# A change to a kernel

A Trainium2 kernel in raw Bass. Each change is traced through the code before it is run; then its result is given, and at the end why.

## The inputs

From the reference program:

~~~python
D_MODEL = 2048
BATCH = 1
SEQ = 512
DEPTH = 2
ROPE_THETA = 10000.0
ROPE_DIM = 64
Q_BLOCK = 128
NORM_EPS = 1e-6
NEG_INF = -1e30
DA_HEADS = 4
DA_QK_DIM = 64
DA_V_DIM = 128
DA_WIDTH = DA_HEADS * DA_V_DIM
DA_SUBLN_EPS = 1e-5
SW_HEADS = 16
SW_KV_HEADS = 2
SW_HEAD_DIM = 64
SW_WINDOW = 128
SW_WIDTH = SW_HEADS * SW_HEAD_DIM
SW_KV_WIDTH = SW_KV_HEADS * SW_HEAD_DIM
MLA_HEADS = 4
MLA_NOPE_DIM = 128
MLA_ROPE_DIM = 64
MLA_V_DIM = 128
MLA_Q_RANK = 512
MLA_KV_RANK = 512
MLA_WIDTH = MLA_HEADS * MLA_V_DIM
D_MIX = DA_WIDTH + SW_WIDTH + MLA_WIDTH
IN_SPLITS = (
    2 * DA_HEADS * DA_QK_DIM, 2 * DA_HEADS * DA_QK_DIM, DA_WIDTH, DA_WIDTH,
    SW_WIDTH, SW_KV_WIDTH, SW_KV_WIDTH, SW_WIDTH,
    MLA_Q_RANK, MLA_KV_RANK, MLA_ROPE_DIM, MLA_WIDTH,
)
D_IN = 5952
DEPTH_2 = 1
D_MIX_2 = D_MODEL
POOL_WIDTH = D_MIX_2 // 2
SSM_WIDTH = D_MIX_2 - POOL_WIDTH
POOL_WINDOWS = (2, 4, 8, 16)
N_POOL_GROUPS = len(POOL_WINDOWS)
POOL_GROUP = POOL_WIDTH // N_POOL_GROUPS
def setup_inputs(seed=0):
    out = dict(first_inputs(seed))
    for name, value in second_inputs(seed + 1).items():
        if name != "x":
            out[name + "_2"] = value
    return out
def setup_inputs(seed=0):
    import zlib
    import numpy as np
    out = dict(_drawn_inputs(seed))
    spreads = {}
    factors = {'diff_subln_w': 2.817,
     'sink_logits': 4.522,
     'mla_q_norm_w': 8.0,
     'mla_kv_norm_w': 8.0,
     'norm_gain_2': 8.0,
     'pool_scale_2': 23.295,
     'a_re_2': 64.0,
     'a_im_2': 62.968,
     'log_dt_2': 64.0,
     'b_re_2': 64.0,
     'b_im_2': 64.0,
     'c_re_2': 64.0,
     'c_im_2': 64.0,
     'final_gain_2': 7.711,
     'p_2': 8.0,
     'w_ple_2': 8.0,
     'w_ple_gate_2': 8.0}
    for name, (base, spread) in spreads.items():
        noise = np.random.default_rng([zlib.crc32(name.encode()), seed]).standard_normal(out[name].shape)
        drawn = base * np.exp(spread * noise) if base else spread * noise
        out[name] = __import__('jax').numpy.asarray(drawn.astype(out[name].dtype))
    for name, factor in factors.items():
        out[name] = (out[name] * factor).astype(out[name].dtype)
    return out
~~~

## The kernel

This version passes the check below. Parts that the changes do not touch are left out, as marked.

~~~python
from contextlib import ExitStack
import numpy as np
import concourse.bass as bass
from concourse import mybir
F32 = mybir.dt.float32
F32R = mybir.dt.float32r
BF16 = mybir.dt.bfloat16
I32 = mybir.dt.int32
ALU = mybir.AluOpType
ACT = mybir.ActivationFunctionType
AX = mybir.AxisListType.X
P = 128
T = 512
TT = T // P
D = 2048
KT = D // P
LAYERS = 2
# ... lines 18 to 118 left out
        self.eng, self.sem, self.n, self.i, self.per = eng, sem, 0, None, 0
    def link(self, ins):
        ins.then_inc(self.sem, 1)
        self.n += 1
        self.eng.wait_ge(self.sem, self.n if self.i is None else self.i * self.per + self.n)
# ... lines 124 to 134 left out
def build_program(nc, x, positions, w_in, w_uq, w_ukv, w_out, p_2, w_in_2, w_pool_2, w_glu_2, w_out_2, w_ple_2,
                  w_ple_gate_2, params, ssm_params, consts, out):
    at, UNITS, ROUNDS = plan_units()
    with ExitStack() as ctx:
        def sb(name, shape, dt=F32):
            return ctx.enter_context(nc.sbuf_tensor(name, shape, dt))
        def sem(name):
            return ctx.enter_context(nc.semaphore(name))
        act_hi = sb("act_hi", [P, KT, T], F32R)
        act_lo = sb("act_lo", [P, KT, T], F32R)
        with nc.sbuf_tensor("tiles_r", [P, KT, T], F32R) as tiles_r:
            pass
        tiles = sb("tiles", [P, KT, T])
        w_raw = sb("w_raw", [P, RING, UK, UC])
        w_hi = sb("w_hi", [P, RING, UK, UC], F32R)
        w_lo = sb("w_lo", [P, RING, UK, UC], F32R)
        with nc.sbuf_tensor("gates_b", [P, 8, T], F32) as gates_b:
            pass
        sub_hi = sb("sub_hi", [P, 4, T], F32R)
        sub_lo = sb("sub_lo", [P, 4, T], F32R)
        with nc.sbuf_tensor("att_r", [P, 9216], F32R) as att_r:
            pass
        att = sb("att", [P, 9216])
        cos_t = sb("cos_t", [P, T])
# ... lines 159 to 164 stand in the diff
        col = sb("col", [P, 240])
        small = sb("small", [P, 64])
        tiles_flat = tiles[:, :, :].rearrange("p k n -> p (k n)")
        ident, perm = cst[:, 0:128], cst[:, 452:580]
        band = cst[:, 128:384]
        pos_i, angle, turns = att[:, 8192:8704].bitcast(I32), att[:, 8192:8704], att[:, 8704:9216]
        prob = [att[:, 0:1024], att[:, 1024:2048], att[:, 8192:9216]]
        prob_t = att[:, 2048:4096].rearrange("p (b n) -> p b n", b=2)
        k_dup = att[:, 4096:5120].rearrange("p (g n) -> p g n", g=2)
        v_b = att[:, 5120:5632].rearrange("p (t n) -> p t n", t=4)
        k_b = att[:, 5632:6144]
        gate = att[:, 6144:7168].rearrange("p (f n) -> p f n", f=2)
        tanh_g = att[:, 7168:8192].rearrange("p (f n) -> p f n", f=2)
        sq = att[:, 8192:9216].rearrange("p (f n) -> p f n", f=2)
        rstd_lat = sq[:, 1]
        rot = [att[:, T * b:T * b + T] for b in range(4)]
        wide = att[:, 0:8192].rearrange("p (k n) -> p k n", k=KT)
# ... lines 182 to 192 left out
        b_st = att[:, 0:2048].rearrange("p (k r n) -> p k r n", k=8, r=2)
        c_st = att[:, 2048:4096].rearrange("p (k r n) -> p k r n", k=8, r=2)
        cs_sn = [(att[:, 4096:4608], att[:, 4608:5120]), (cos_t[:], sin_t[:])]
        s_buf = [(att[:, 5120:5632], att[:, 5632:6144]), (att[:, 7168:7680], att[:, 7680:8192])]
        z_re, z_im = att[:, 6144:6656], att[:, 6656:7168]
        chunk_no = cst[:, 452:452 + CHUNKS]
        gate_raw = att[:, 8192:9216].rearrange("p (f n) -> p f n", f=2)
        gate2, tanh2 = att[:, 8192:8704], att[:, 8704:9216]
        p_feat = att[:, 8192:9216].rearrange("p (k n) -> p k n", k=2)
        ab_st = tiles_flat[:, 0:2048].rearrange("p (k r n) -> p k r n", k=8, r=2)
        ca_st = tiles_flat[:, 2048:4096].rearrange("p (k r n) -> p k r n", k=8, r=2)
        cb_st = cst[:, 128:384].rearrange("p (k n) -> p k n", k=8)
        gates_p = att[:, 4096:8192].rearrange("p (k n) -> p k n", k=8)
        tanh_s = [cos_t, sin_t]
        gates_s = att[:, 0:4096].rearrange("p (k n) -> p k n", k=8)
        wide_flat = att[:, 0:8192]
        scol = sb("scol", [P, 7, 32])
        def qk_high(k):
            return sub_hi[:, k] if k < 4 else sub_lo[:, k - 4]
        def wide_slot(w, slot):
            return w[:, slot].rearrange("p k n -> p (k n)").rearrange("p (k n) -> p k n", k=2)
        v_feat = att[:, 3072:3584]
        q_stack = att_r[:, 4096:6144].rearrange("p (h n) -> p h n", h=4)
        KR_HI, KR_LO = 11, 8
        def own_rows(h):
            return slice(64 * (h % 2), 64 * (h % 2) + 64)
        NOPE_AT = {1: 1, 4: 2, 7: 3}
        def other_rows(h):
            return own_rows(h + 1)
        SSM_AT = 4096
        b_raw = att[:, SSM_AT:SSM_AT + 1024].rearrange("p (r k c) -> p r k c", r=2, k=32)
        c_raw = att[:, SSM_AT + 1024:SSM_AT + 3072].rearrange("p (r k d n) -> p r k d n", r=2, k=8, d=2)
        pole_in = sin_t[:, 0:POLE_COLS].rearrange("p (r k) -> p r k", r=3)
        pole_tmp = cos_t[:, 0:160].rearrange("p (r k) -> p r k", r=5)
        bd = tiles_flat[:, 0:2048].rearrange("p (r k n) -> p r k n", r=2, k=8)
        lre, ang, sn, tmp, den = (pole_tmp[:, k] for k in range(5))
        half_sin, f_hi, f_lo, q_re, q_im, n_re, n_im = (scol[:, k] for k in range(7))
        are, aim, mag = pole_in[:, 0], pole_in[:, 1], lre
        STEPS = 16
        def units_by(m):
            return 4 + 2 * (m + 1)
        gemm_ps = ctx.enter_context(nc.psum_tensor("gemm_ps", [P, 2, T], F32))
        s_ps = ctx.enter_context(nc.psum_tensor("s_ps", [P, 2, T], F32))
        to_ps = ctx.enter_context(nc.psum_tensor("to_ps", [P, 4, T], F32))
        t_ps, o_ps = to_ps[:, 0:2], to_ps[:, 2:4]
        a_scores = [s_ps[:, :, :], to_ps[:, 1:3]]
# ... lines 239 to 258 left out
        lat_in, lat_hi, lat_ready = sem("lat_in"), sem("lat_hi"), sem("lat_ready")
        rope_mm, roped = sem("rope_mm"), sem("roped")
        c_rope_hi, c_rope_ready = sem("c_rope_hi"), sem("c_rope_ready")
        c_nope_hi, c_nope_ready = sem("c_nope_hi"), sem("c_nope_ready")
        rot_in = [sem(f"rot_in{b}") for b in range(4)]
        gate_tanh, gate_done, gate_out = sem("gate_tanh"), sem("gate_done"), sem("gate_out")
        gates_in, x_back, x_out = sem("gates_in"), sem("x_back"), [sem(f"x_out{c}") for c in range(3)]
        xnew = sem("xnew")
        scores, shifted, maxed, exped, normed = (sem(k) for k in ("scores", "shifted", "maxed", "exped", "normed"))
        p_tp, p_copied, pv_done, o_taken = (sem(k) for k in ("p_tp", "p_copied", "pv_done", "o_taken"))
        kv_dup = sem("kv_dup")
        kv_taken, v_tp, v_in = sem("kv_taken"), sem("v_tp"), sem("v_in")
        ple_taken = sem("ple_taken")
# ... lines 272 to 277 stand in the diff
        ahead_mm, ahead_taken, ahead_out, ahead_back = (sem(k) for k in (
            "ahead_mm", "ahead_taken", "ahead_out", "ahead_back"))
        poles_in, ssm_in, ssm_tp, ssm_tpc = sem("poles_in"), sem("ssm_in"), sem("ssm_tp"), sem("ssm_tpc")
        ssm_exp, ssm_e0 = sem("ssm_exp"), sem("ssm_e0")
        turns_done, ang_done, trig_done, bu_done = (sem(k) for k in (
            "turns_done", "ang_done", "trig_done", "bu_done"))
        state_done, ssm_y = sem("state_done"), sem("ssm_y")
        gelu_y, gelu_sq, gelu_in, gelu_tanh, gelu_done = (sem(k) for k in (
            "gelu_y", "gelu_sq", "gelu_in", "gelu_tanh", "gelu_done"))
        g_ready, gates_back, gates_scaled = sem("g_ready"), sem("gates_back"), sem("gates_scaled")
        pool_ready, pool_hi, pool_split = sem("pool_ready"), sem("pool_hi"), sem("pool_split")
        pool_in = sem("pool_in")
        p_in, pt_hi, pt_ready = sem("p_in"), sem("pt_hi"), sem("pt_ready")
# ... lines 291 to 337 left out
        def _(sp):
# ... lines 339 to 365 left out
            for l in range(LAYERS):
# ... lines 367 to 371 left out
                for j in range(4):
                    slot_free(u0 + j)
                    for half in range(2):
                        load(None, j, w_raw[:, j, :, half * 64:half * 64 + 64],
# ... lines 376 to 445 left out
            def glu_load(r):
                for j in range(2):
                    u = u0 + glu_unit(r, j)
                    slot_free(u)
                    for half in range(2):
                        c = r * 128 + 1024 - half * 1024
                        load(None, u % RING, w_raw[:, u % RING, :, half * 128:half * 128 + 128],
# ... lines 453 to 482 left out
            for l in range(LAYERS):
                for c in range(2):
                    for f in range(2):
                        sp.dma_start(wide[:, 8 + 4 * l + 2 * c + f].rearrange("p (k n) -> p k n", k=2),
# ... lines 487 to 500 left out
        def _(pool):
            pool.nop().then_inc(wlo_done, RING)
            with pool.Fori(0, UNITS // RING) as i:
                for s in range(RING):
                    for half in range(2):
                        k = slice(2 * half, 2 * half + 2)
                        pool.wait_ge(whi_done, i * (2 * RING) + (2 * s + half + 1))
                        ins = pool.tensor_tensor(w_lo[:, s, k], w_raw[:, s, k], w_hi[:, s, k].bitcast(F32), ALU.subtract)
# ... lines 509 to 513 left out
        def _(act):
            own = Chain(act, act_own)
            split_to = [0]
            def split_one(u, slot, turn):
                act.wait_ge(raw_in[slot], turn * 32 + 32)
                act.wait_ge(mm_done, u * 2 + 2)
                for k in range(0, UK, 2):
                    act.copy(w_hi[:, slot, k:k + 2], w_raw[:, slot, k:k + 2]).then_inc(whi_done, 1)
# ... lines 522 to 562 left out
            def exp_step(l, br, m):
# ... lines 564 to 576 left out
                else:
                    nk = (qb + 1) * 128
                    for c in range(2 if br == "A" else 1):
                        src = s_ps[:, n % 2, 0:nk] if br == "C" else a_scores[n % 2][:, c, 0:nk]
# ... lines 581 to 584 left out
            def pt_step(l, br, m):
# ... lines 586 to 590 left out
                if br == "B":
                    v = t_ps[:, :, :].rearrange("p a (s k q) -> p (a s) k q", s=2, k=2)
                    o = prob_t[:, b, :].rearrange("p (a k q) -> p a k q", a=4, k=2)
                    if qb:
                        act.copy(prob_t[:, b, :], t_ps[:, :, :].rearrange("p a n -> p (a n)")).then_inc(p_copied, 1)
                    else:
                        act.copy(o[:, :, 1], v[:, :, 1]).then_inc(p_copied, 1)
                else:
                    nk = (qb + 1) * 128
                    act.copy(prob_t[:, b, 0:nk], t_ps[:, 0, 0:nk]).then_inc(p_copied, 1)
# ... lines 601 to 608 left out
            def nope_split(l, h):
                act.wait_ge(mm_done, unit_end(("ukv", l), 4))
                act.wait_ge(c_rope_ready, 5 * l + 1)
                act.copy(sub_hi[:, h], tiles[:, 12 + h]).then_inc(c_nope_hi, 1)
                act.copy(sub_lo[:, h], tiles[:, h]).then_inc(c_nope_hi, 1)
            def qk_split(l, i):
# ... lines 615 to 617 left out
                act.copy(qk_high(ROPE_A[i]), tiles[:, ROPE_A[i]]).then_inc(qk_hi, 1)
# ... lines 619 to 648 left out
            def raw_out(key, first, pairs_out):
                for r in range(pairs_out):
                    for f in range(2):
                        act.wait_ge(mm_done, unit_end(key, 6 + r) + f + 1)
                        act.copy(tiles[:, first + 2 * r + f], (gemm_ps, s_ps)[r][:, f, :]).then_inc(bank_taken[f], 1)
# ... lines 654 to 660 left out
            def split_x0(c):
# ... lines 662 to 664 left out
                for kt in range(4 * c, 4 * c + 4):
                    act.activation(act_hi[:, kt], tiles[:, kt], ACT.Copy, scale=C("pre", kt)).then_inc(hi_done, 1)
                    act.activation(wide[:, kt], tiles[:, kt], ACT.Square).then_inc(sq_done, 1)
# ... lines 668 to 686 left out
            for l in range(LAYERS):
                through(("ckv", l), 4)
                root(f"cq{l}")
                for kt in range(4):
# ... lines 691 to 693 left out
                    act.copy(sub_hi[:, kt], tiles[:, 4 + kt]).then_inc(lat_hi, 1)
# ... lines 695 to 703 left out
                for kt in range(4):
                    act.wait_ge(lat_in, 8 * l + 4 + kt + 1)
                    act.wait_ge(mm_done, unit_end(("uq", l), 4))
                    act.copy(sub_hi[:, kt], tiles[:, kt]).then_inc(lat_hi, 1)
# ... lines 708 to 714 left out
                for h in range(2):
                    act.copy(q_stack[own_rows(h), h], tiles[own_rows(h), 9]).then_inc(c_rope_hi, 1)
                through(("ukv", l), 2)
                act.wait_ge(roped, l * ROPE_N + ROPES["C"] + 3)
                act.copy(tiles_r[:, KR_HI], tiles[:, 8]).then_inc(c_rope_hi, 1)
                for h in range(2, 4):
                    act.copy(q_stack[own_rows(h), h], tiles[own_rows(h), 10]).then_inc(c_rope_hi, 1)
                through(("ukv", l), 4)
                attention(l, "C", ("bg0", l), g + 2)
                through(("av", l), 2)
                for i in range(4):
                    qk_split(l, i)
                through(("av", l), 6)
                for i in range(4, 7):
                    qk_split(l, i)
                through(("av", l), 8)
                attention(l, "A", ("cg", l), g + 4)
# ... lines 732 to 737 stand in the diff
                through(("bq", l), 12)
                attention(l, "B", ("ag", l), g + 6)
                act.wait_ge(pv_done, ATT_ITEMS * (l + 1))
                act.wait_ge(gate_done, 2 * (g + 8))
                act.wait_ge(normed, ATT_ITEMS * (l + 1))
                act.wait_ge(p_copied, ATT_ITEMS * (l + 1))
                act.wait_ge(y_ready, Y_GATED * (l + 1))
                if l:
                    for s in x_out:
                        act.wait_ge(s, 16 * l)
                act.dma_start(wide, x_dram[:, :, :] if l else x).then_inc(x_back, 16)
                act.dma_start(gates_b[:, 4:6, :], p_2[:, :, :]).then_inc(ahead_in, 16)
                act.dma_start(gates_b[:, 6:8, :], w_ple_2[0].rearrange("(k p) f -> p k f", p=P)
# ... lines 751 to 764 left out
                for i in range(4):
                    act.copy(sub_hi[:, i], gates_b[:, 4 + i]).then_inc(ahead_hi, 1)
# ... lines 767 to 774 left out
                def ahead_take(c):
                    act.wait_ge(ahead_mm, 4 * l + 2 * c + 2)
                    for f in range(2):
                        act.copy(gates_b[:, 2 + 4 * f:4 + 4 * f, 256 * c:256 * c + 256],
                                 (s_ps, t_ps)[c][:, f, :].rearrange("p (k n) -> p k n", k=2)).then_inc(ahead_taken, 1)
                ahead_take(0)
                through(("wo", l), 32)
                for kt in range(KT):
# ... lines 783 to 792 left out
                    act.activation(wide[:, kt], tiles[:, kt], ACT.Square).then_inc(sq_done, 1)
                    if kt % 4 == 3 and kt > 4:
                        split_until(at[("cq", 1) if l == 0 else ("si", 0)][0] + {7: 6, 11: 8, 15: 12}[kt])
                    if kt in (7, 11, 15):
                        part = slice(0 if kt == 7 else kt - 3, kt + 1)
                        act.dma_start(x_dram[:, part, :], tiles[:, part, :]).then_inc(x_out[kt // 4 - 1], 16)
                if l == LAYERS - 1:
                    act.wait_ge(sq_sum, 6 * l + 6)
                    act.dma_start(att[:, SSM_AT:SSM_AT + SSM_COLS],
# ... lines 802 to 833 left out
            def gates_out(r):
# ... lines 835 to 837 left out
                for f in range(2):
                    act.wait_ge(mm_done, unit_end(("sg", 0), 4 * r + 3) + f + 1)
                    act.copy(gate_raw[:, f], gemm_ps[:, f, :]).then_inc(bank_taken[f], 1)
# ... lines 841 to 874 left out
            act.dma_start(att[:, 0:8192].rearrange("p (k n) -> p k n", k=KT), gate_dram[:, :, :]).then_inc(gates_back, 16)
# ... lines 876 to 882 left out
            def pool_split_hi(r):
                for k in range(2):
# ... lines 885 to 887 left out
                    act.copy(sub_hi[:, 2 * (r % 2) + k], tiles[:, 2 * GROUPS[r] + k]).then_inc(pool_hi, 1)
# ... lines 889 to 941 left out
            act.dma_start(wide, x_dram[:, :, :]).then_inc(x_back, 16)
# ... lines 943 to 945 left out
            for k in range(2):
                act.copy(sub_hi[:, k], p_feat[:, k]).then_inc(pt_hi, 1)
            through(("wo2", 0), 34)
            act.wait_ge(mm_done, unit_end(("wo2", 0), 34))
            for kt in range(KT):
                act.wait_ge(bank_taken[kt % 2], at[("wo2", 0)][1] + kt // 2 + 2)
                act.copy(act_hi[:, kt], tiles[:, kt]).then_inc(hi_done, 1)
# ... lines 953 to 983 left out
            act.copy(sin_t[:], s_ps[:, 0, :]).then_inc(fin_gained, 1)
# ... lines 985 to 987 left out
        def _(dve):
# ... lines 989 to 997 left out
            def lo_part(version, kt, scale, place=None):
                slot = kt if place is None else place
                dve.wait_ge(hi_done, VERS[version] + slot + 1)
                if scale is None:
                    ins = tt(act_lo[:, slot], tiles[:, kt], act_hi[:, slot].bitcast(F32), ALU.subtract)
                else:
                    ins = stt(act_lo[:, slot], tiles[:, kt], scale, act_hi[:, slot].bitcast(F32), ALU.mult, ALU.subtract)
# ... lines 1005 to 1033 left out
            def latent(l, which, first, gain):
                n0 = 8 * l + 4 * which
                for kt in range(5):
# ... lines 1037 to 1039 left out
                    if kt:
                        dve.wait_ge(lat_hi, n0 + kt)
                        tt(sub_lo[:, kt - 1], tiles[:, first + kt - 1], sub_hi[:, kt - 1].bitcast(F32),
                           ALU.subtract).then_inc(lat_ready, 1)
# ... lines 1044 to 1062 left out
            def rope(l, br, views, first=0):
                for k, t in enumerate(views, first):
# ... lines 1065 to 1070 left out
                    own.mark(tt(t_ps[:, n % 2, :], t_ps[:, n % 2, :] if swapped else rot[n % 4], sin_t[:], ALU.mult))
                    own.link(tt(t, t, cos_t[:], ALU.mult))
                    tt(t, t, t_ps[:, n % 2, :], ALU.add).then_inc(roped, 1)
            def max_step(l, br, m):
# ... lines 1075 to 1080 left out
                if br == "B":
                    w0 = 0 if qb else 128
                    dve.wait_ge(p_tp, n - 2)
                    for j in range(4):
                        last = dve.tensor_tensor_reduce(prob[n % 3][:, 256 * j + w0:256 * j + 256],
                                                        s_ps[:, j // 2, j % 2 * 256 + w0:j % 2 * 256 + 256],
# ... lines 1087 to 1094 left out
                else:
                    nk, nc_ = (qb + 1) * 128, 2 if br == "A" else 1
                    src = s_ps[:, n % 2:n % 2 + 1, 0:nk] if br == "C" else a_scores[n % 2][:, :, 0:nk]
                    own.link(dve.reduce_max(sm[:, 0:nc_], src, AX))
                    ts(sm[:, 4:4 + nc_], sm[:, 0:nc_], -SCALE[br], None, ALU.mult).then_inc(maxed, 1)
            def norm_step(l, br, m):
# ... lines 1101 to 1112 left out
                elif br == "A":
                    own.link(dve.reciprocal(sm[:, 20:22], sm[:, 8:10]))
                    own.link(ts(p1, p1, sm[:, 21:22], C("lam", l), ALU.mult, ALU.mult))
                    stt(p0, p0, sm[:, 20:21], p1, ALU.mult, ALU.subtract).then_inc(normed, 1)
# ... lines 1117 to 1131 left out
            def nope_low(l, h):
                for kt, high, n in ((12 + h, sub_hi, 2 * h - 1), (h, sub_lo, 2 * h)):
                    dve.wait_ge(c_nope_hi, 6 * l + n)
                    tt(tiles_r[:, kt], tiles[:, kt], high[:, h].bitcast(F32), ALU.subtract).then_inc(c_nope_ready, 1)
            def qk_low(l, i):
                k = ROPE_A[i]
                dve.wait_ge(qk_hi, 8 * l + i + 1)
                tt(tiles_r[:, k], tiles[:, k], qk_high(k).bitcast(F32), ALU.subtract).then_inc(qk_ready, 1)
# ... lines 1140 to 1155 left out
                        max_step(l, br, m)
                    if br == "B" and m == 15:
                        gate_take(g0 + GATES_AT[br][16], key, GATES_AT[br][16], (0,))
                    if 1 <= m < 17:
                        norm_step(l, br, m - 1)
                    if br == "B":
                        for i in Y_LO_AT.get(m, ()):
                            lo_part(f"y{l}", Y_ORDER[i], 0.5, i)
            dve.memset(mask_b[:], 1.0).then_inc(busy_set, 1)
            for b in bank_taken:
                dve.nop().then_inc(b, 1)
            dve.memset(C("half_pi"), 1.5707963267948966)
            dve.memset(C("eps"), EPS).then_inc(eps_set, 1)
# ... lines 1169 to 1175 stand in the diff
                for n in (8, 4, 2, 1):
                    ins = tt(wide_flat[:, 0:n * T], wide_flat[:, 0:n * T], wide_flat[:, n * T:2 * n * T], ALU.add)
                    if n > 1:
                        own.link(ins)
                    else:
                        ins.then_inc(ssq_in, 1)
            for kt in range(KT):
                lo_part("x0", kt, C("pre", kt))
            sum_squares(0)
            dve.wait_ge(cst_in, 16)
            dve.tensor_copy(ident_b[:], ident)
            dve.wait_ge(busy_done, 1)
            dve.tensor_copy(mask_b[:], cst[:, 256:384]).then_inc(ready, 1)
# ... lines 1189 to 1208 left out
            def lambdas():
                dve.wait_ge(lam_exp, 1)
                own.link(tt(C("lam", 0, 2), C("elam", 0, 2), C("elam", 2, 2), ALU.subtract))
                for l in range(LAYERS):
                    own.link(ts(C("lam", l), C("lam", l), LAM_INIT[l], None, ALU.add))
            def pole_angles():
# ... lines 1215 to 1226 left out
                own.link(tt(f_lo, tmp, f_hi, ALU.subtract))
# ... lines 1228 to 1232 left out
            def pole_inputs():
# ... lines 1234 to 1246 left out
                own.link(tt(q_im, q_im, tmp, ALU.subtract))
                own.link(ts(n_re, n_re, 1.0, None, ALU.add))
                own.link(tt(q_im, q_im, den, ALU.mult))
            for l in range(LAYERS):
# ... lines 1251 to 1260 left out
                take(1, tiles[:, 8], ps=t_ps)
                for r in range(2):
# ... lines 1263 to 1265 left out
                    if r == 0:
# ... lines 1267 to 1269 left out
                        dve.tensor_copy(C("rcol", 0, 4), t_ps[:, 0, :].rearrange("p (t n) -> p t n", t=4)[:, :, 0])\
# ... lines 1271 to 1297 left out
                tt(tiles_r[:, KR_LO], tiles[:, 8], tiles_r[:, KR_HI].bitcast(F32), ALU.subtract).then_inc(c_rope_ready, 1)
                for h in range(4):
                    if h == 2:
                        dve.wait_ge(c_rope_hi, 5 * l + 5)
                    tt(q_stack[other_rows(h), h], tiles[own_rows(h), 9 + h // 2], q_stack[own_rows(h), h].bitcast(F32),
                       ALU.subtract).then_inc(c_rope_ready, 1)
                for b, ps in enumerate((s_ps, o_ps)):
# ... lines 1305 to 1314 left out
                def av_take(b):
                    round_done(("av", l), 7, b)
                    for t in range(2):
                        ins = ts(tiles[:, 8 + 2 * b + t], (s_ps, o_ps)[b][:, t, :], C("rcol", 2 * b + t), None, ALU.mult)
                    ins.then_inc(bank_taken[b], 1)
                rope(l, "A", [tiles[:, k] for k in ROPE_A[0:5]])
                for i in range(4):
                    qk_low(l, i)
                rope(l, "A", [tiles[:, k] for k in ROPE_A[5:7]], 5)
                for i in range(4, 7):
                    qk_low(l, i)
                av_take(0)
                rope(l, "A", [tiles[:, ROPE_A[7]]], 7)
                av_take(1)
                attention(l, "A", ("cg", l), g + 4)
                dve.wait_ge(o_taken, 12 * l + 8)
                y4 = tiles[:, 0:4]
# ... lines 1332 to 1337 stand in the diff
                             1.0 / 128, SUB_EPS, ALU.mult, ALU.add)
                ins.then_inc(sub_var, 1)
                for f in range(2):
                    round_done(("bq0", l), 3, f)
                    take(f, tiles[:, 4 + f])
                dve.wait_ge(sub_sqrt, l + 1)
                own.link(dve.reciprocal(att[:, 2048:4096], att[:, 2048:4096]))
                own.link(stt(y4, y4, C("sub", l), att[:, 2048:4096].rearrange("p (k n) -> p k n", k=4),
                             ALU.mult, ALU.mult))
                for f, dst in enumerate((k_b, v_feat)):
                    round_done(("bkv", l), 3, f)
                    tt(dst, o_ps[:, f, :], rstd[:], ALU.mult).then_inc(kv_taken, 1)
                def bq_take(r):
# ... lines 1351 to 1360 left out
                for gg in range(2):
                    for half in range(2):
                        ins = dve.tensor_copy(k_dup[64 * half:64 * half + 64, gg], k_b[64 * gg:64 * gg + 64])
# ... lines 1364 to 1372 left out
                for first, count in ((0, 2), (2, 2), (4, 3)):
# ... lines 1374 to 1383 left out
                    if first == 2:
                        for i in range(4):
                            dve.wait_ge(ahead_hi, 4 * l + i + 1)
                            tt(sub_lo[:, i], gates_b[:, 4 + i], sub_hi[:, i].bitcast(F32),
                               ALU.subtract).then_inc(ahead_ready, 1)
# ... lines 1389 to 1399 left out
                for kt in range(KT + 2):
                    if kt < KT:
# ... lines 1402 to 1406 left out
                        stt(tiles[:, kt], o_ps[:, 1, :], C("post", 16 * l + kt), wide[:, kt],
                            ALU.mult, ALU.add).then_inc(xnew, 1)
                    if 1 <= kt <= KT:
                        dve.wait_ge(xnew, KT * l + kt)
                        lo_part(f"x{l + 1}", kt - 1, pre[kt - 1])
                    if 10 <= kt < 16:
                        dve.wait_ge(sq_done, KT * (l + 1) + kt - 1)
                        if kt > 10:
                            dve.wait_ge(sq_sum, 6 * l + kt - 10)
                        tt(wide[:, 7], wide[:, 7], wide[:, kt - 2], ALU.add).then_inc(sq_sum, 1)
                dve.wait_ge(sq_sum, 6 * (l + 1))
                own.link(tt(wide_flat[:, 0:4 * T], wide_flat[:, 0:4 * T], wide_flat[:, 4 * T:8 * T], ALU.add))
                own.link(tt(wide_flat[:, 0:2 * T], wide_flat[:, 0:2 * T], wide_flat[:, 2 * T:4 * T], ALU.add))
# ... lines 1420 to 1425 stand in the diff
                for f in range(2):
                    round_done(("si", 0), 6 + r if r < 2 else 4 * r + 3, f)
                    take(f, tiles[:, 8 + 2 * r + f], ps=(gemm_ps, s_ps, t_ps, gemm_ps)[r])
            for s in x_out[:2]:
                dve.wait_ge(s, 16 * LAYERS)
            take_inputs(0)
            take_inputs(1)
            dve.wait_ge(ssm_in, 16)
            bb = tiles_flat[:, 2048:3072].rearrange("p (r k c) -> p r k c", r=2, k=32)
            bt = tiles_flat[:, 3072:3584].rearrange("p (k c) -> p k c", k=32)
            bd_g = tiles_flat[:, 0:2048].rearrange("p (r k g c) -> p r k g c", r=2, k=32, g=2)
            qc = [scol[:, 3 + r, :].unsqueeze(2).broadcast_to([P, 32, 16]) for r in range(2)]
            own.link(tt(bb[:, 0], b_raw[:, 0], qc[0], ALU.mult))
            own.link(tt(bt, b_raw[:, 1], qc[1], ALU.mult))
            own.link(tt(bb[:, 0], bb[:, 0], bt, ALU.subtract))
# ... lines 1441 to 1447 left out
            ab = att[:, 8192:9216].rearrange("p (r k c) -> p r k c", r=2, k=32)
# ... lines 1449 to 1451 left out
            own.link(tt(ab[:, 0], ab[:, 0], bt, ALU.subtract))
# ... lines 1453 to 1458 left out
            for i, ps in enumerate((s_ps, t_ps)):
# ... lines 1460 to 1466 left out
            ct = att[:, 4096:5120].rearrange("p (k q c) -> p k q c", k=8, q=4)
# ... lines 1468 to 1476 left out
            own.link(tt(ca4[1], ca4[1], ct, ALU.subtract))
            take_inputs(3)
            dve.wait_ge(ssm_tpc, 2)
            for i, ps in enumerate((s_ps, t_ps)):
                ins = dve.tensor_copy(att[:, 1024 * i:1024 * i + 1024], ps[:, :, :].rearrange("p a n -> p (a n)"))
# ... lines 1482 to 1489 left out
            for i, ps in enumerate((s_ps, t_ps)):
                ins = dve.tensor_copy(tiles_flat[:, 1024 * i:1024 * i + 1024], ps[:, :, :].rearrange("p a n -> p (a n)"))
            ins.then_inc(ssm_tp, 1)
            one = ones[:, 0:1].broadcast_to([P, CHUNKS])
            own.link(dve.tensor_tensor_scan(chunk_no, one, one, -1.0, ALU.mult, ALU.add))
            dve.nop().then_inc(ssm_tp, 1)
            HALVES = [slice(h * CHUNKS, (h + 1) * CHUNKS) for h in range(2)]
            def angles(n):
                c, s = cs_sn[n % 2]
                dve.wait_ge(turns_done, n + 1)
                for k in (1, 2):
                    for h, v in enumerate(HALVES):
                        mark = own.mark(stt(s[:, v], chunk_no, scol[:, k, 2 * n + h:2 * n + h + 1], s[:, v], ALU.mult,
                                            ALU.subtract if k == 1 else ALU.add))
# ... lines 1504 to 1506 left out
                tt(s, s, c, ALU.subtract).then_inc(ang_done, 1)
            def state_step(n):
                c, s = cs_sn[n % 2]
                u_re, u_im = ((s_ps, t_ps)[n % 2][:, :, r * CHUNKS:(r + 1) * CHUNKS] for r in range(2))
# ... lines 1511 to 1521 left out
                m_dif = own.mark(tt(u_re, zi, u_re, ALU.subtract))
# ... lines 1523 to 1549 left out
                own.link(tt(sr, sr, u_re, ALU.subtract))
# ... lines 1551 to 1562 left out
            def wp_out(r):
                g = GROUPS[r]
                dve.wait_ge(g_ready, 8)
                for f in range(2):
                    round_done(("glu", 0), wp_unit(r), f)
                    stt(tiles[:, 2 * g + f], (s_ps, t_ps, o_ps, s_ps)[r][:, f, :], C("pscale", 2 * g + f),
                        gates_p[:, 2 * g + f], ALU.mult, ALU.mult).then_inc(wp_taken, 1)
            def pool_tile(k, nth):
# ... lines 1571 to 1577 left out
                stt(v, src, 1.0 / w, v, ALU.mult, ALU.subtract).then_inc(pool_ready, 1)
# ... lines 1579 to 1586 left out
            def pool_split_lo(r):
                for k in range(2):
                    dve.wait_ge(pool_hi, 2 * r + k + 1)
                    tt(sub_lo[:, 2 * (r % 2) + k], tiles[:, 2 * GROUPS[r] + k], sub_hi[:, 2 * (r % 2) + k].bitcast(F32),
                       ALU.subtract).then_inc(pool_split, 1)
# ... lines 1592 to 1597 left out
            def pool_round(r):
                for f in range(2):
# ... lines 1600 to 1603 left out
                    else:
                        tt(t, (s_ps, t_ps, o_ps)[r - 1][:, f, :], rstd[:], ALU.mult).then_inc(pool_in, 1)
# ... lines 1606 to 1642 left out
            for k in range(8):
                dve.wait_ge(hi_done, VERS["g"] + k + 1)
                stt(act_lo[:, k], tiles[:, 8 + k], 0.5, act_hi[:, k].bitcast(F32), ALU.mult,
                    ALU.subtract).then_inc(act_ready, 1)
# ... lines 1647 to 1654 left out
            def lo_y2(kt):
                slot = (kt + 8) % 16
                dve.wait_ge(hi_done, VERS["y2"] + kt + 1)
                stt(act_lo[:, slot], tiles[:, kt], 0.5 if kt < 8 else 0.25, act_hi[:, slot].bitcast(F32),
                    ALU.mult, ALU.subtract).then_inc(act_ready, 1)
# ... lines 1660 to 1687 left out
            def add_residual(i):
                for f in range(2):
                    round_done(("wo2", 0), wo2_unit(i, 3), f)
                    k = 2 * i + f
                    tt(tiles[:, k], gemm_ps[:, f, :], wide[:, k], ALU.add).then_inc(bank_taken[f], 1)
            def ple_take(r):
# ... lines 1694 to 1696 left out
                dve.tensor_copy(wide[:, 2 * r:2 * r + 2], (s_ps, o_ps)[r % 2][:, :, :]).then_inc(ple_taken, 1)
            add_residual(0)
            for k in range(2):
                dve.wait_ge(pt_hi, k + 1)
                tt(sub_lo[:, k], p_feat[:, k], sub_hi[:, k].bitcast(F32), ALU.subtract).then_inc(pt_ready, 1)
# ... lines 1702 to 1714 left out
            with dve.Fori(0, 7) as i:
                own.enter(i, 6)
                for f in range(2):
                    at_k = bass.ds(i * 1024 + f * 512, T)
                    w, t = wide_flat[:, at_k], tiles_flat[:, at_k]
# ... lines 1720 to 1727 left out
            for f in range(2):
                w, t = wide[:, 14 + f], tiles[:, 14 + f]
# ... lines 1730 to 1737 left out
        def _(pe):
# ... lines 1739 to 1772 left out
            def tokens_unit(u, slot, op, k0, first, last):
                pe.wait_ge(wlo_done, u + (RING + 1))
                hi, lo = wide_slot(w_hi, slot), wide_slot(w_lo, slot)
                for t in range(TT):
                    for k in range(2):
                        a_hi, a_lo = (v[:, k0 + k, t * 128:(t + 1) * 128] for v in op)
                        mm = product((s_ps, o_ps)[t // 2][:, t % 2, :], a_hi, a_lo, hi[:, k], lo[:, k],
# ... lines 1780 to 1794 left out
            def ones_product(norm, squares=(sq[:, 0],), lasts=None):
                pe.wait_ge(ssq_in, SSQ[norm])
                for i, s in enumerate(squares):
                    if i and lasts is not None:
                        pe.wait_ge(last_sq, lasts + i)
                    mm = pe.matmul(o_ps[:, 0, :], ones[:], s, start=i == 0, stop=i == len(squares) - 1)
                mm.then_inc(ssq_out, 1)
            def token_sums(square, first, last):
                for t in range(TT):
                    mm = pe.matmul(o_ps[:, 1, t:t + 1], square[:, t * P:(t + 1) * P], ones[:, 0:1], start=first and t == 0,
# ... lines 1805 to 1814 left out
            def spread(count, ps=o_ps):
                pe.wait_ge(inv_ready, count)
                pe.matmul(ps[:, 0, :], ones[:], rstd[:], start=True, stop=True).then_inc(spread_done, 1)
            def ple_ahead(l, c, f):
                cut = slice(256 * c + 128 * f, 256 * c + 128 * f + 128)
                pe.wait_ge(ahead_ready, 4 * l + 4)
                for k in range(2):
                    mm = product((s_ps, t_ps)[c][:, f, :], sub_hi[:, 2 + k, cut], sub_lo[:, 2 + k, cut], sub_hi[:, k],
                                 sub_lo[:, k], k == 0, k == 1)
                mm.then_inc(ahead_mm, 1)
            def first_pairs(key, version, layers_done):
                u0, r0 = at[key]
                groups = [(p, f, slice(128 * f, 128 * f + 128)) for p in range(2) for f in range(2)]
                def part(j, k, ps_groups):
                    first, last, kt = j == 0 and k == 0, j == 3 and k == 3, 4 * j + k
                    pe.wait_ge(hi_done, VERS[version] + kt + 1)
                    for p, f, w in ps_groups:
                        ps, slot = (gemm_ps, s_ps)[p][:, f, :], (2 * j + p) % RING
# ... lines 1833 to 1839 left out
                    for p, f, w in ps_groups:
                        ps, slot = (gemm_ps, s_ps)[p][:, f, :], (2 * j + p) % RING
# ... lines 1842 to 1845 left out
                for j in range(4):
# ... lines 1847 to 1849 left out
                    if j == 0 and not layers_done:
                        for p in range(2):
                            for k in range(UK):
                                part(j, k, groups[2 * p:2 * p + 2])
                    else:
                        for k in range(UK):
                            part(j, k, groups)
            def rope(l, br, views, first=0):
                for k, (t, sems) in enumerate(views, first):
# ... lines 1859 to 1862 left out
                    pe.matmul(t_ps[:, n % 2, :], perm, t, start=True, stop=True).then_inc(rope_mm, 1)
            def score_step(l, br, m):
                n, h, qb = item(l, br, m)
                q = slice(qb * 128, qb * 128 + 128)
# ... lines 1867 to 1880 left out
                if br == "B":
# ... lines 1882 to 1885 left out
                    for a in range(2):
                        for s in range(2):
                            mm = pe.matmul(s_ps[:, a, s * 256 + w0:(s + 1) * 256],
# ... lines 1889 to 1893 left out
                if br == "A":
# ... lines 1895 to 1898 left out
                    for i, (left, right) in enumerate(((q_hi, k_hi), (q_hi, k_lo), (q_lo, k_hi))):
                        for c in range(2):
                            rows = slice(64 * c, 64 * c + 64)
                            pe.matmul(a_scores[n % 2][:, c, 0:nk], left[rows, q], right[rows, 0:nk],
                                      start=i == 0, stop=i == 2, skip_group_check=True)
                else:
                    c = n % 2
                    if h:
                        if qb == 0:
                            pe.wait_ge(c_nope_ready, 6 * l + 2 * h)
                        product(s_ps[:, c, 0:nk], sub_hi[:, h, q], tiles_r[:, 12 + h, q], sub_lo[:, h, 0:nk],
                                tiles_r[:, h, 0:nk], True, False)
                    else:
                        pe.matmul(s_ps[:, c, 0:nk], tiles[:, 12 + h, q], tiles[:, h, 0:nk], start=True, stop=False,
# ... lines 1913 to 1915 left out
                    pe.matmul(s_ps[:, c, 0:nk], q_stack[:, h, q], tiles_r[:, KR_HI, 0:nk], start=False, stop=False,
                              skip_group_check=True)
                    pe.matmul(s_ps[:, c, 0:nk], q_stack[:, h, q], tiles_r[:, KR_LO, 0:nk], start=False, stop=True,
                              skip_group_check=True)
                for c in range(2) if br == "A" else (n % 2,):
                    mm = pe.matmul((a_scores[n % 2] if br == "A" else s_ps)[:, c, q], ident_b[:], mask_b[:],
                                   start=False, stop=True, skip_group_check=True)
                mm.then_inc(scores, 1)
            def tp_step(l, br, m):
# ... lines 1925 to 1933 left out
                for a, k in blocks:
                    mm = pe.transpose(t_ps[:, a, k * 128:(k + 1) * 128],
                                      prob[n % 3][:, a * 512 + k * 128:a * 512 + (k + 1) * 128], ident)
                mm.then_inc(p_tp, 1)
            def pv_step(l, br, m):
                n, h, qb = item(l, br, m)
                b = n % 2
                q = slice(qb * 128, qb * 128 + 128)
# ... lines 1942 to 1981 left out
            for _ in range(36):
                mm = pe.matmul(s_ps[:, 0, :], mask_b[:], mask_b[:].unsqueeze(1).broadcast_to([P, 4, P]),
                               start=True, stop=True)
            mm.then_inc(busy_done, 1)
            for l in range(LAYERS):
                first_pairs(("cq", l), f"x{l}", l)
                if l == 0:
                    pe.wait_ge(cst_in, 16)
                    pe.wait_ge(ready, 1)
                u0 = at[("ckr", l)][0]
                if l:
                    pe.wait_ge(ahead_taken, 4 * l)
                for j in range(4):
                    pe.wait_ge(wlo_done, u0 + j + (RING + 1))
                    for k in range(UK):
                        mm = product(t_ps[:, 1, :], w_hi[:, j, k, 0:128], w_lo[:, j, k, 0:128], act_hi[:, 4 * j + k],
# ... lines 1998 to 2004 stand in the diff
                    if j == 2:
                        ones_product(f"cq{l}")
                one_pair(("ckv", l), 1, 0)
                pe.wait_ge(rstd_done, NORMS[f"x{l}"] + 1)
                for t in range(TT):
                    mm = pe.transpose(t_ps[:, 0, t * 128:(t + 1) * 128], rstd[:, t * 128:(t + 1) * 128], ident)
                mm.then_inc(rcol_tp, 1)
                for j in range(1, 4):
                    one_pair(("ckv", l), 1, j)
                u0, r0 = at[("uq", l)]
                if l == 0:
                    pe.wait_ge(lam_sum, 1)
                    pe.matmul(o_ps[:, 1, 0:4], ones[0:64, :], C("prod", 0, 4)[0:64], start=True, stop=True)\
# ... lines 2018 to 2028 left out
                for j in range(8):
                    one_pair(("bg1", l), j // 4, j % 4)
                    if j == 1:
                        ones_product(f"ckv{l}")
# ... lines 2033 to 2042 left out
                    pe.wait_ge(o_taken, 12 * l)
                for n in range(2):
                    tokens_unit(u0 + 2 + n, 2 + n, sub_op, 2 * n, n == 0, n == 1)
                pe.wait_ge(bank_taken[0], r0 + 4)
                pe.wait_ge(roped, l * ROPE_N + 3)
                attention(l, "C", ("bg0", l))
                pairs(("aqk", l), 4)
                pe.wait_ge(p_copied, l * ATT_ITEMS + 16)
                pe.wait_ge(o_taken, 12 * l + 4)
                for n in range(8):
                    tokens_unit(at[("av", l)][0] + n, n % 4, wide_op, 2 * n, n == 0, n == 7)
                pe.wait_ge(bank_taken[0], at[("av", l)][1] + 2)
                attention(l, "A", ("cg", l))
# ... lines 2056 to 2066 stand in the diff
                    unit(at[("bkv", l)][0] + j, j, None, PAIR, wide_op, j * UK, UK, j == 0, j == 3, o_ps)
                r1 = at[("bq", l)][1]
                for j in range(4):
                    one_pair(("bq", l), 0, j)
                pe.wait_ge(sub_var, l + 1)
                for j in range(4):
                    one_pair(("bq", l), 1, j)
                    if j == 1:
                        pe.wait_ge(kv_taken, 2 * l + 2)
                        for t in range(TT):
                            mm = pe.transpose(o_ps[:, 0, t * 128:(t + 1) * 128], v_feat[:, t * 128:(t + 1) * 128], ident)
                        mm.then_inc(v_tp, 1)
                for j in range(4):
# ... lines 2080 to 2085 left out
                    one_pair(("wo", l), 0, j, tiles_of=f"y{l}")
                pairs(("wo", l), 7, first=1)
                for j in range(4):
                    one_pair(("wo", l), 7, j)
                    if j == 2:
                        first_square(f"post{l}", sq[:, 0])
                last_square(last_sqs[0], 2 * l + 1, False)
                last_square(last_sqs[1], 2 * l + 2, True)
                ple_ahead(l, 0, 0)
                spread(l + 1)
                ple_ahead(l, 0, 1)
                ple_ahead(l, 1, 0)
                ple_ahead(l, 1, 1)
# ... lines 2099 to 2105 stand in the diff
                for k in range(8):
                    for r in range(2):
                        ps = (s_ps if k < 4 else t_ps)[:, k % 4 // 2, (k % 2) * 256 + r * 128:(k % 2) * 256 + r * 128 + 128]
                        mm = pe.transpose(ps, c_raw[:, r, k].rearrange("p d n -> p (d n)") if v == 1 else bd[:, r, k], ident)
                mm.then_inc(ssm_tpc, 1)
            def last_inputs(j):
                u0, r0 = at[("si", 0)]
                unit(u0 + 12 + j, j, [r0 + 1, r0 + 1], PAIR, wide_op, j * UK, UK, j == 0, j == 3)
            last_inputs(0)
            last_inputs(1)
            pe.wait_ge(ssm_in, 16)
            for f in range(2):
                pe.wait_ge(bank_taken[f], at[("si", 0)][1] + 4)
# ... lines 2119 to 2134 left out
            def inputs_step(m):
# ... lines 2136 to 2143 left out
                chs = [slice(32 * q, 32 * q + 32) for q in (2 * (m % 2), 2 * (m % 2) + 1)]
                for r in range(2):
                    ps = [(s_ps, t_ps)[m % 2][:, h, r * CHUNKS:(r + 1) * CHUNKS] for h in range(2)]
# ... lines 2147 to 2152 left out
            def outputs_pair(k):
# ... lines 2154 to 2158 left out
                for q in range(4):
                    ch, (re, im) = slice(32 * q, 32 * q + 32), s_buf[q // 2]
                    y = o_ps[ch, k % 2, :].rearrange("p (j e) -> p e j", e=2)
                    h = slice(q % 2 * CHUNKS, (q % 2 + 1) * CHUNKS)
# ... lines 2163 to 2184 left out
            one_pair(("pi", 0), 1, 0, ps=s_ps)
            one_pair(("pi", 0), 1, 1, ps=s_ps)
            outputs_pair(STEPS // 2 - 1)
            one_pair(("pi", 0), 1, 2, ps=s_ps)
            one_pair(("pi", 0), 1, 3, ps=s_ps)
            pe.wait_ge(state_done, STEPS)
            for j in range(4):
                one_pair(("pi", 0), 2, j, ps=t_ps)
# ... lines 2193 to 2195 left out
            def wp_product(r):
# ... lines 2197 to 2202 left out
                unit(u, u % RING, None, PAIR, sub_op, 2 * (r % 2), 2, True, True, (s_ps, t_ps, o_ps, s_ps)[r])
# ... lines 2204 to 2224 left out
            def ple_product(r):
# ... lines 2226 to 2228 left out
                unit(u, u % RING, None, PAIR, sub_op, 0, 2, True, True, (s_ps, o_ps)[r % 2])
# ... lines 2230 to 2250 left out
            spread(LAYERS + 1, s_ps)
# ... lines 2252 to 2277 left out
~~~

## The check

Each version is built for the chip and then run in the instruction-level simulator with its race detector on. The run must end, and the outputs must be finite and agree with the reference within bounds. A version can fail by a data race, a semaphore race, a deadlock, NaN or inf, wrong values, a read of memory that it has not written, or a refusal by the build. The simulator fills memory that was never written with NaN and refuses most reads of bytes that still belong to an earlier tile.

## Change 1, to the kernel above

~~~diff
--- before.py
+++ after.py
@@ -159,6 +159,8 @@
         sin_t = sb("sin_t", [P, T])
         rstd = sb("rstd", [P, T])
         cst = sb("cst", [P, CONST["end"]])
+        with nc.sbuf_tensor("ones_r", [P, P], F32R) as ones_r:
+            pass
         ones = sb("ones", [P, P])
         ident_b = sb("ident_b", [P, P], BF16)
         mask_b = sb("mask_b", [P, P], BF16)
@@ -272,6 +274,7 @@
         trig_in, trig_out = sem("trig_in"), sem("trig_out")
         lam_sum, lam_mm, lam_exp = sem("lam_sum"), sem("lam_mm"), sem("lam_exp")
         sub_sq, sub_mm, sub_var, sub_sqrt = sem("sub_sq"), sem("sub_mm"), sem("sub_var"), sem("sub_sqrt")
+        sub_sq_hi, sub_sq_split = sem("sub_sq_hi"), sem("sub_sq_split")
         y_ready, sq_sum = sem("y_ready"), sem("sq_sum")
         qk_hi, qk_ready = sem("qk_hi"), sem("qk_ready")
         ahead_in, ahead_hi, ahead_ready = sem("ahead_in"), sem("ahead_hi"), sem("ahead_ready")
@@ -732,6 +735,10 @@
                 act.wait_ge(gate_out, 16 * SPILLED * (l + 1))
                 act.wait_ge(scores, l * ATT_ITEMS + FIRST["A"] + 16)
                 act.dma_start(gates_b[:, :, :], gate_dram[:, 4:12, :]).then_inc(gates_in, 16)
+                act.wait_ge(sub_sq, l + 1)
+                for i in range(2):
+                    act.copy(att_r[:, 2048 + 1024 * i:3072 + 1024 * i], att[:, 1024 * i:1024 * i + 1024])\
+                        .then_inc(sub_sq_hi, 1)
                 through(("bq0", l), 4)
                 act.wait_ge(sub_var, l + 1)
                 act.activation(att[:, 2048:4096], att[:, 2048:4096], ACT.Sqrt).then_inc(sub_sqrt, 1)
@@ -1169,7 +1176,8 @@
             dve.memset(C("magic", 0), MAGIC)
             dve.memset(C("magic", 1), -MAGIC)
             dve.memset(C("gelu_1"), 1.0)
-            dve.memset(ones[:], 1.0)
+            own.link(dve.memset(ones[:], 1.0))
+            dve.tensor_copy(ones_r[:], ones[:])
             dve.wait_ge(par_in, 16)
             def sum_squares(v):
                 dve.wait_ge(sq_done, KT * (v + 1))
@@ -1332,6 +1340,11 @@
                 dve.wait_ge(p_tp, l * ATT_ITEMS + 32)
                 dve.wait_ge(pv_done, l * ATT_ITEMS + 32)
                 tt(att[:, 0:2048].rearrange("p (k n) -> p k n", k=4), y4, y4, ALU.mult).then_inc(sub_sq, 1)
+                for i in range(2):
+                    half = slice(1024 * i, 1024 * i + 1024)
+                    dve.wait_ge(sub_sq_hi, 2 * l + i + 1)
+                    tt(att_r[:, half], att[:, half], att[:, 2048 + 1024 * i:3072 + 1024 * i], ALU.subtract)\
+                        .then_inc(sub_sq_split, 1)
                 dve.wait_ge(sub_mm, l + 1)
                 for i, ps in enumerate((s_ps, t_ps)):
                     ins = ts(att[:, 2048 + 1024 * i:3072 + 1024 * i], ps[:, :, :].rearrange("p a n -> p (a n)"),
@@ -1420,6 +1433,7 @@
                 own.mark(tt(wide[:, 0], wide[:, 0], wide[:, 1], ALU.add))
                 dve.wait_ge(sq_done, KT * (l + 2))
                 own.link(tt(wide[:, 14], wide[:, 14], wide[:, 15], ALU.add))
+                own.link(tt(wide[:, 0], wide[:, 0], wide[:, 14], ALU.add))
                 dve.nop().then_inc(ssq_in, 1)
             rms(f"x{LAYERS}")
             def take_inputs(r):
@@ -1998,7 +2012,7 @@
                                      act_lo[:, 4 * j + k], j == 0 and k == 0, j == 3 and k == 3)
                     mm.then_inc(mm_done, 2)
                     if j == 1:
-                        ones_product(f"x{l}", [wide[:, 0], wide[:, 14]] if l else [wide[:, 0]])
+                        ones_product(f"x{l}", [wide[:, 0]])
                 u0, first_free = at[("ckv", l)][0], at[("cq", l)][1] + 1
                 for j in range(4):
                     unit(u0 + j, j, [first_free, first_free], PAIR, wide_op, j * UK, UK, j == 0, j == 3)
@@ -2056,11 +2070,13 @@
                 for j in range(4):
                     one_pair(("bq0", l), 0, j)
                     if j == 2:
-                        pe.wait_ge(sub_sq, l + 1)
+                        pe.wait_ge(sub_sq_split, 2 * l + 2)
                         pe.wait_ge(p_copied, l * ATT_ITEMS + 32)
                         for k in range(4):
-                            mm = pe.matmul((s_ps if k < 2 else t_ps)[:, k % 2, :], ones[:],
-                                           att[:, 512 * k:512 * k + 512], start=True, stop=True)
+                            for part in range(2):
+                                at_k = 2048 * (1 - part) + 512 * k
+                                mm = pe.matmul((s_ps if k < 2 else t_ps)[:, k % 2, :], ones_r[:],
+                                               att_r[:, at_k:at_k + 512], start=part == 0, stop=part == 1)
                         mm.then_inc(sub_mm, 1)
                 pe.wait_ge(o_taken, 12 * l + 8)
                 for j in range(4):
@@ -2099,7 +2115,7 @@
             first_pairs(("si", 0), f"x{LAYERS}", LAYERS)
             pe.wait_ge(ahead_taken, 4 * LAYERS)
             one_pair(("si", 0), 2, 0, ps=t_ps)
-            ones_product(f"x{LAYERS}", [wide[:, 0], wide[:, 14]])
+            ones_product(f"x{LAYERS}", [wide[:, 0]])
             for j in range(1, 4):
                 one_pair(("si", 0), 2, j, ps=t_ps)
             def state_rows(v):
~~~

### Trace

1. Hunks in order.
   - `ones_r`: an F32R [P, P] tensor opened and released just before `ones`.
   - Semaphores: `sub_sq_hi` and `sub_sq_split`.
   - ScalarE: waits `sub_sq`, then two copies of att 0:2048 into att_r 2048:4096.
   - VectorE start: `memset(ones)` is linked, then copied to `ones_r`.
   - VectorE sub-norm: two subtracts into att_r 0:2048, incrementing `sub_sq_split`.
   - VectorE square sum: wide[0] += wide[14].
   - TensorE: two `ones_product` calls drop wide[14]. The sub-norm matmul becomes four pairs over `ones_r` and `att_r`, into s_ps and t_ps.

2. Does `ones_r` name the bytes of `ones`? The context closes before `ones = sb("ones", [P, P])`, with the same shape and element size. This is the form of `tiles_r`/`tiles` and `att_r`/`att`, whose views are used interchangeably. No net space is added.
   - Writers: `own.link(dve.memset(ones[:], 1.0))`, then `dve.tensor_copy(ones_r[:], ones[:])`. The Trainium skill's VectorE page warns that a same-engine read after write needs a semaphore. `link` supplies it: it increments, then does `wait_ge(self.sem, ...)`.
   - The in-place copy covers exactly the same elements, so there is no shifted overlap. 1.0 is exact in either format, so F32 readers of `ones` see 1.0.

3. Can TensorE read `ones` or `ones_r` before the copy? The first printed TensorE work uses `mask_b` only. The x0 `ones_product` begins with `pe.wait_ge(ssq_in, SSQ[norm])`. That increment is on the last `tt` of `sum_squares(0)`, later in VectorE's strict FIFO and after further linked waits. The lambda matmul waits `lam_sum` and follows that product. Covered.

4. ScalarE hi copies. VectorE issues `tt(att[:, 0:2048]..., y4, y4, ALU.mult).then_inc(sub_sq, 1)`. ScalarE waits `sub_sq` at l+1: 1 for layer 0, 2 for layer 1.
   - i=0 copies att 0:1024 to att_r 2048:3072. i=1 copies 1024:2048 to 3072:4096. The bounds are inside 9216 and the ranges are disjoint.
   - Does anybody still use att 2048:4096? `prob_t` lives there. Its TensorE readers are the PV matmuls, and VectorE waits `pv_done, l * ATT_ITEMS + 32` before the square. The chain pv_done → square → sub_sq → ScalarE orders the overwrite. Its writer, `pt_step`, is ScalarE itself, and TensorE consumed those writes.
   - `v_feat` (3072:3584) is written only after `sub_sqrt`, later in VectorE's program.

5. VectorE lo parts. Layer 0 waits `sub_sq_hi` at 1 and 2; layer 1 at 3 and 4. ScalarE adds two per layer and is the only incrementer, in order.
   - i=0 reads att 0:1024 and 2048:3072 and writes 0:1024 in place. The hi copy has finished its read when its increment arrives.
   - Is VectorE's own square visible? The first subtract waits on a ScalarE copy, which itself waited on the square's completion. For i=1 the same holds with 1024:2048 and 3072:4096.
   - Both inputs are SBUF tensors over all 128 partitions, so they share a start quadrant. The value is a − round(a), rounded on write to F32R.

6. The sub-norm matmul. TensorE waits `sub_sq_split, 2 * l + 2`: 2, then 4. VectorE increments twice per layer.
   - k=0: part 0 reads 2048:2560 (hi) with start; part 1 reads 0:512 (lo) with stop, both into s_ps bank 0.
   - k=2: 3072:3584, then 1024:1536, into t_ps bank 0.
   - k=3: 3584:4096, then 1536:2048, into t_ps bank 1.
   - Each output is 512 fp32, one whole bank, as the PSUM page requires, and each pair is consecutive. No second group's clear falls between start and stop.
   - Both operands are F32R, each written through an F32R view: `ones_r` by `tensor_copy`, att_r by `act.copy` and `tt`. The result is the sum of hi+lo squares, close to the old fp32 sum.
   - Are s_ps and t_ps free? Waiting for the split implies the old `sub_sq` event, and `p_copied, l * ATT_ITEMS + 32` is kept. The former ordering therefore remains.

7. After the matmul, VectorE waits `sub_mm`, set by k=3 part 1. TensorE completes matmuls in order, so all eight reads have ended. Then VectorE overwrites 2048:4096 with the variance. ScalarE's hi writes are ordered before that by `sub_sq_hi`. ScalarE's Sqrt on those bytes waits `sub_var`. No unordered pair appears.

8. Could the new ScalarE wait deadlock? ScalarE now stalls before `through(("bq0", l), 4)`, so units not yet split wait.
   - `sub_sq` needs `o_taken` 12l+8, `p_tp` 32 and `pv_done` 32, all products of attention A. TensorE runs `one_pair(("bq0", l), 0, j)` after attention A, so none of them needs bq0.
   - Could attention A be waiting for a cg unit not yet split? ScalarE has already passed `gate_out, 16 * SPILLED * (l + 1)` and its own attention loop. The exact split schedule inside that loop is left out. The printed gate wait does not prove that cg is done.
   - ScalarE then copies, and TensorE reaches j == 2. VectorE waits `sub_mm`, which needs bq0 pairs that ScalarE splits without waiting for VectorE's variance. No cycle among printed lines.

9. Square sum for x1 and x2. Squares 8 to 13 go into wide[7] through `wide[:, kt - 2]` for kt 10..15. The tree folds 0:8 to 0:2, then wide[0] += wide[1] under `mark`; wide[14] += wide[15] is linked. The total is wide[0] + wide[14], exactly once per tile.
   - Is the marked result visible to the new add? `Chain`'s mark body is left out; if it counts as link does, the following link waits for the whole count, including it.
   - The new add is linked before `dve.nop().then_inc(ssq_in, 1)`, so the nop cannot run ahead of it.
   - Both TensorE callers, x1 in the layer loop and x2 in the si part, now take `[wide[:, 0]]`. With one square, start and stop are both true. x0 already used one. No consumer of the dropped product remains.

10. Is the later `own.enter(i, 6)` count disturbed? The added links raise the base before the Fori. `n` is kept by Chain, so the base grows with it; the body of `enter` is unprinted. Two more semaphores are added; the total cannot be formed from the printed lines, and the growth is small.

11. Weighing. No printed line yields a fault. The riskiest new access is ScalarE's overwrite of att 2048:4096, the former `prob_t`. It is closed by `dve.wait_ge(pv_done, l * ATT_ITEMS + 32)` ahead of the square that feeds `sub_sq`. The residual risks are the hidden split schedule (deadlock) and the `mark` body (race). The forecast is a pass.

Verdict before the run: it passes the check (chance of passing: 87 in 100).

### Result

The version read memory that it had not written, or went out of bounds.

~~~text
RuntimeError: Attempt to read data for sbuf tensor ones (id: 23) accessed memory that's potentially conflicting with
  - ones_r (line 162, 
~~~

## Trying a fix

The message, cut after "line 162,", refuses a read of `ones` (id 23) because its bytes conflict with `ones_r`. The order is: `dve.memset(ones[:], 1.0)`, then `dve.tensor_copy(ones_r[:], ones[:])` makes `ones_r` the last writer, then F32 readers such as `ones_product` read `ones[:]`. The added copy set it off. Most reads of bytes last written under one aliased name must be under that name; before the change, printed F32 reads of F32R results use `.bitcast(F32)` on the writer's tensor. The repair makes `ones` an F32 view of `ones_r`, covering left-out readers without adding space. The copy takes its 1.0 from `gelu_1`, so the only printed write to `ones_r` is F32R. The low subtract has the same slip: it reads through `att` the columns from 2048 that ScalarE wrote through `att_r`.

~~~diff
--- before.py
+++ after.py
@@ -160,7 +160,6 @@
         rstd = sb("rstd", [P, T])
         cst = sb("cst", [P, CONST["end"]])
-        with nc.sbuf_tensor("ones_r", [P, P], F32R) as ones_r:
-            pass
-        ones = sb("ones", [P, P])
+        ones_r = sb("ones_r", [P, P], F32R)
+        ones = ones_r[:, :].bitcast(F32)
         ident_b = sb("ident_b", [P, P], BF16)
         mask_b = sb("mask_b", [P, P], BF16)
@@ -1176,7 +1175,6 @@
             dve.memset(C("magic", 0), MAGIC)
             dve.memset(C("magic", 1), -MAGIC)
-            dve.memset(C("gelu_1"), 1.0)
-            own.link(dve.memset(ones[:], 1.0))
-            dve.tensor_copy(ones_r[:], ones[:])
+            own.link(dve.memset(C("gelu_1"), 1.0))
+            dve.tensor_copy(ones_r[:], C("gelu_1").broadcast_to([P, P]))
             dve.wait_ge(par_in, 16)
             def sum_squares(v):
@@ -1344,5 +1342,5 @@
                     half = slice(1024 * i, 1024 * i + 1024)
                     dve.wait_ge(sub_sq_hi, 2 * l + i + 1)
-                    tt(att_r[:, half], att[:, half], att[:, 2048 + 1024 * i:3072 + 1024 * i], ALU.subtract)\
+                    tt(att_r[:, half], att[:, half], att_r[:, 2048 + 1024 * i:3072 + 1024 * i].bitcast(F32), ALU.subtract)\
                         .then_inc(sub_sq_split, 1)
                 dve.wait_ge(sub_mm, l + 1)
~~~

Every read of the ones now names `ones_r`, directly or as a view, and the subtract reads the high half under its writer's name. The link orders the `gelu_1` memset before the broadcast copy; link count and SBUF total stay equal. Remaining risks are a left-out use of `ones` that needs a tensor handle, a left-out read of stale `att` columns after the `att_r` writes, and a later fault hidden so far. A pass is likely. Chance of passing: 81 in 100.

The patched version passed the check.

The pass confirms that both patched places satisfy the check together; neither was tested alone, and the patched version was not run on a chip. The patch only quiets the check: the same bytes hold 1.0 and the subtract reads the same data in the same order. It gives up the separate F32 tensor `ones`. Another place to mend is each read of `ones` after the copy, as `ones_r[:].bitcast(F32)`.

## Why change 1 failed

The deciding rule comes from the message and the stated check: bytes belong to the tensor name that last wrote them, and most reads through another name over the same bytes are refused until that name writes them again. Before the change `ones` had no overlay, so no other name could own its bytes. In att, the square and its matmul both used `att`.

On a chip (not run) only the checker objects: operands are addresses, the copy is ordered by `link`, and 1.0 survives the F32R write.

The trace in hindsight. Step 2 went wrong: it says the `tiles_r`/`tiles` and `att_r`/`att` views "are used interchangeably" and that "F32 readers of `ones` see 1.0". It checked values and ordering, not ownership. The kernel reads rounded data under the name that wrote it: `tiles_r[:, KR_HI].bitcast(F32)` in the `KR_LO` subtract, and `q_stack[own_rows(h), h].bitcast(F32)` over `att_r`. Those casts would be pointless if the names were interchangeable. Step 3 then proved only that the copy precedes the readers, which is exactly the order that gets them refused.

Step 5 passed over the same slip in the low subtract. The failing run did not reach that read, and the patched version mends it without testing it alone. Step 11's "No printed line yields a fault" is therefore false; its pass rested on steps 2 and 5.

To carry over. When a change adds a second tensor name over the same SBUF bytes, or adds writes through a second name that is already there, list every read that follows a write through either name. Check that each read uses the name that last wrote those bytes, with a bitcast if needed.
